# A change to a kernel

A Trainium2 kernel in Tile. Each change is traced through the code before it is run; then its result is given, and at the end why.

## The inputs

From the reference program:

~~~python
D_MODEL = 1024
BATCH = 1
SEQ = 256
DEPTH = 2
N_MIXERS = 2
HEAD_DIM = 64
NSA_HEADS = D_MODEL // HEAD_DIM
NSA_KV_GROUPS = 4
NSA_HEADS_PER_GROUP = NSA_HEADS // NSA_KV_GROUPS
CMP_BLOCK = 32
CMP_STRIDE = 16
CMP_HIDDEN = 256
SLC_BLOCK = 64
SLC_TOPK = 16
WINDOW = 512
Q_BLOCK = 128
N_BRANCHES = 3
NSA_Q_WIDTH = NSA_HEADS * HEAD_DIM
NSA_KV_WIDTH = NSA_KV_GROUPS * HEAD_DIM
NSA_PROJ = NSA_Q_WIDTH + 2 * N_BRANCHES * NSA_KV_WIDTH + N_BRANCHES * NSA_HEADS
ROPE_THETA = 500000.0
ROPE_DIM = HEAD_DIM // 4
RWKV_HEAD_SIZE = 64
RWKV_HEADS = D_MODEL // RWKV_HEAD_SIZE
DECAY_LORA = 64
AAA_LORA = 64
MV_LORA = 32
GATE_LORA = 160
D_FF = 4 * D_MODEL
N_NSA = (DEPTH + N_MIXERS - 1) // N_MIXERS
N_RWKV = DEPTH // N_MIXERS
N_VRES = max(N_RWKV - 1, 0)
NORM_EPS = 1e-5
GN_EPS = 64e-5
NEG_INF = -1e30
SEL_FORCE = 1e30
kernel_name = "nsa_rwkv7_hybrid_trunk"
~~~

The reference program's inputs, by name, type and shape:

~~~text
x: float32 [1, 256, 1024]
norm_mix: float32 [2, 1024]
norm_mlp: float32 [2, 1024]
norm_final: float32 [1024]
mlp_w1: float32 [2, 1024, 4096]
mlp_w2: float32 [2, 4096, 1024]
nsa_w_in: float32 [1, 1024, 2608]
nsa_cmp_pe_k: float32 [1, 32, 64]
nsa_cmp_w1_k: float32 [1, 2048, 256]
nsa_cmp_w2_k: float32 [1, 256, 64]
nsa_cmp_pe_v: float32 [1, 32, 64]
nsa_cmp_w1_v: float32 [1, 2048, 256]
nsa_cmp_w2_v: float32 [1, 256, 64]
nsa_w_out: float32 [1, 1024, 1024]
rwkv_x_mix: float32 [1, 6, 1024]
rwkv_w_rkv: float32 [1, 3, 1024, 1024]
rwkv_w0: float32 [1, 1024]
rwkv_w1: float32 [1, 1024, 64]
rwkv_w2: float32 [1, 64, 1024]
rwkv_a0: float32 [1, 1024]
rwkv_a1: float32 [1, 1024, 64]
rwkv_a2: float32 [1, 64, 1024]
rwkv_g1: float32 [1, 1024, 160]
rwkv_g2: float32 [1, 160, 1024]
rwkv_k_k: float32 [1, 1024]
rwkv_k_a: float32 [1, 1024]
rwkv_r_k: float32 [1, 1024]
rwkv_ln_w: float32 [1, 1024]
rwkv_ln_b: float32 [1, 1024]
rwkv_w_out: float32 [1, 1024, 1024]
rwkv_v0: float32 [0, 1024]
rwkv_v1: float32 [0, 1024, 32]
rwkv_v2: float32 [0, 32, 1024]
~~~

## The kernel

This version passes the check below. Parts that the changes do not touch are left out, as marked.

~~~python
from contextlib import ExitStack
import numpy as np
import concourse.bass as bass
import concourse.tile as tile
from concourse import mybir
from concourse._compat import with_exitstack
F32 = mybir.dt.float32
F32R = mybir.dt.float32r
AF = mybir.ActivationFunctionType
ALU = mybir.AluOpType
AX = mybir.AxisListType
PSUM = bass.MemoryType.PSUM
D = 1024
S = 256
NT = S // 128
KT = D // 128
DFF = 4 * D
H = 16
DH = 64
G = 4
NCMP = 15
EPS = 1e-5
GN_EPS = 64e-5
SCALE = DH ** -0.5
NEG = -1e30
KAPPA = -0.5 * float(np.exp(-0.5))
C = 64
NCH = S // C
(V_GN0, V_GM0, V_GN1, V_GM1, V_MR, V_MW, V_MK, V_MV, V_MA, V_MG,
 V_A0, V_KK, V_KA, V_RK) = range(14)
NV = 14
NSA_ORDER = ("K a0 h0 h1 l2 q0 q1 q2 q3 h2 G l3 T0 s0 a1 h3 s1 w0 H q4 q5 q6 q7 w1 "
             "C0 T1 s2 C1 s3 s4 P0 v0 v1 w2 P1 v2 s5 w3 s6 w4 v3 w5 v4 v5 w6 s7 v6 w7 v7").split()
LAG = 2
TAIL = 4
NF = DFF // 128
NPERM, NMID, NSLOT = 12, 18, 29
def _mlp_order():
    o, done = [], 0
    for f in range(NF):
        o.append((0, f))
        if f >= LAG and done < NF - TAIL:
            o.append((1, done))
            done += 1
    return o + [(1, f) for f in range(done, NF)]
# ... lines 46 to 83 left out
CONST, COFF = _consts()
def _chunk_b(w, k0, c0):
    return w[k0 * 128:(k0 + 2) * 128, c0:c0 + 512].reshape(2, 128, 512).transpose(1, 0, 2).reshape(128, 1024)
def _chunk_a(w, c0):
    return w[:, c0:c0 + 128].reshape(8, 128, 128).transpose(1, 0, 2).reshape(128, 1024)
def _head_order():
    return [(2 * gp + s) * 4 + hg for gp in range(2) for hg in range(4) for s in range(2)]
def _prepare(i):
    i = {k: np.asarray(v) for k, v in i.items()}
# ... lines 93 to 105 left out
    def mlp(l):
        w2s = i["mlp_w2"][l].reshape(NF, 128, D)
        for j, f in _mlp_order():
            ch.append(w2s[f] if j else _chunk_a(i["mlp_w1"][l], f * 128))
    mlp(0)
    rkv = i["rwkv_w_rkv"][0]
# ... lines 112 to 117 left out
    def ktile(w):
        return f(w.reshape(-1, 128, w.shape[1]).transpose(1, 0, 2).reshape(128, -1))
# ... lines 120 to 139 left out
_INS = ["wb", "x", "wg", "cw1k", "cw1v", "cw2", "vecs", "l1", "w2", "a2", "g2", "rows", "cst"]
@with_exitstack
def trunk(ctx: ExitStack, tc: tile.TileContext, wb, x_in, wg, cw1k, cw1v, cw2, vecs_in, l1, w2, a2, g2, rows,
          cst_in, out, stage=99, dbg=None):
    nc = tc.nc
    mm = nc.tensor.matmul
    act = nc.scalar.activation
    V = nc.vector
    P = nc.gpsimd
    cons = ctx.enter_context(tc.tile_pool(name="cons", bufs=1))
    wpool = ctx.enter_context(tc.tile_pool(name="wpool", bufs=1))
    ps = ctx.enter_context(tc.tile_pool(name="ps", bufs=4, space=PSUM))
    x = cons.tile([128, NT, D], F32, name="x")
    cst = cons.tile([128, CONST.shape[1]], F32, name="cst")
    vec = cons.tile([128, vecs_in.shape[1]], F32, name="vec")
    def load_x(t):
        for cb in range(2):
            nc.sync.dma_start(x[:, t, cb * 512:(cb + 1) * 512], x_in[:, t, cb * 512:(cb + 1) * 512])
# ... lines 158 to 160 left out
    def cc(name, **kw):
        o, n = COFF[name]
        a = cst[:, o:o + n]
        if kw:
            pat = kw.pop("pat")
            a = a.rearrange(pat, **kw)
        return a
    def vcol(v, k):
        return vec[:, v * KT + k:v * KT + k + 1]
    ident = cc("ident")
    neg_half = cons.tile([128, NT], F32, name="neg_half")
    P.memset(neg_half, -0.5)
    act(cons.tile([128, NT], F32, name="warm"), neg_half, AF.Copy)
    def pmm(shape, name):
        return ps.tile(shape, F32, tag="mm", name=name)
    def pacc(name, shape=(128, 512)):
        return ps.tile(list(shape), F32, tag="acc", name=name)
    wnext = [0]
    def wchunk(pattern=None, alloc=None, **dims):
        n = wnext[0]
        wnext[0] += 1
        st = wpool.tile([128, 1024], F32, tag="wst", bufs=4, name=f"wst{n}")
        nc.sync.dma_start(st, wb[n])
        alloc = alloc or (lambda tag: wpool.tile([128, 1024], F32R, tag=tag, bufs=5, name=f"{tag}{n}"))
# ... lines 185 to 187 left out
        V.tensor_tensor(wl, st, wh.bitcast(F32), op=ALU.subtract)
# ... lines 189 to 195 left out
    def big(shape, name, dt=F32, lim=NSLOT, hi=False):
        i = next((j for j in free if hi and j >= NMID), None) or next(j for j in free if j < lim)
        free.remove(i)
        t_ = (cons if i < NPERM else slot_pool[i < NMID]).tile(shape, dt, tag=f"s{i}", name=name)
        held[id(t_)] = (i, t_)
        return t_
    def done(*tiles):
        for t_ in tiles:
            if isinstance(t_, list):
                done(*t_)
            else:
                free.append(held.pop(id(t_))[0])
    def halves(name, dt=F32, n=S, lim=NSLOT, hi=False):
        return [big([128, 4, n], f"{name}{i}", dt, lim, hi) for i in range(2)]
    def kt(h, k, n=1):
        return h[k // 4][:, k % 4] if n == 1 else h[k // 4][:, k % 4:k % 4 + n]
    def mm3(o, lh, ll, rh, rl, first, last):
        mm(o, lh, rh, start=first, stop=False)
        mm(o, lh, rl, start=False, stop=False)
        return mm(o, ll, rh, start=False, stop=last)
    def mean_sq(name, pool, scr=None):
        ms = pool.tile([128, NT], F32, name=f"ms_{name}")
        if scr is None:
            scr = pool.tile([128, D], F32, tag="scr", bufs=1, name=f"scr_{name}")
        for t in range(NT):
            act(scr, x[:, t], AF.Square, accum_out=ms[:, t:t + 1])
        V.tensor_scalar(ms, ms, 1.0 / D, EPS, op0=ALU.mult, op1=ALU.add)
        return ms
    def rsqrt(ms, name, pool):
        r = pool.tile([128, ms.shape[1]], F32, name=f"rs_{name}")
        P.tensor_tensor(r, ms, neg_half[:, :ms.shape[1]], op=ALU.pow)
        return r
    last_split = [None, None]
    def after_split():
        es = ExitStack()
        for i_ in last_split:
            es.enter_context(tc.issue_after(i_.ins))
        return es
    def transposed_split(src, gv, h, l, t, name, cbs=(0, 1)):
        sl = slice(t * 128, (t + 1) * 128)
        for k in (4 * cb for cb in cbs):
            p = pmm([128, 4, 128], f"{name}p")
            for j in range(4):
                nc.tensor.transpose(p[:, j], src[:, t, (k + j) * 128:(k + j + 1) * 128], ident)
            for j in range(4):
                hh = kt(h, k + j)[:, sl]
                last_split[0] = act(hh, p[:, j], AF.Copy, scale=vcol(gv, k + j))
                last_split[1] = V.scalar_tensor_tensor(kt(l, k + j)[:, sl], p[:, j], vcol(gv, k + j), hh.bitcast(F32),
                                                       op0=ALU.mult, op1=ALU.subtract)
    def gemm_b(hT, lT, evac, ncols, ahead=None):
        for _ in gemm_parts(hT, lT, evac, ncols, ahead):
            pass
    def gemm_parts(hT, lT, evac, ncols, ahead=None):
        for cb in range(ncols // 512):
            acc = [pacc(f"acc{t}") for t in range(NT)]
            for kh in range(4):
                wh, wl = ahead.pop(0) if ahead else wchunk("p (k c) -> p k c", k=2)
                for t in range(NT):
                    for k in range(2):
# ... lines 255 to 262 left out
    def out_proj(hT, lT, name, after, tail=TAIL, hold=(), own=2):
# ... lines 264 to 266 left out
        def slot(tag):
            extra.append(big([128, 1024], f"{name}{tag}", F32R))
            return extra[-1]
        def part(kh, cb, t):
            if (kh, cb) not in wch:
                with ExitStack() as he:
                    for x_ in hold[min(len(wch), len(hold) - 1)] if hold else ():
                        he.enter_context(tc.issue_after(x_))
                    wch[kh, cb] = wchunk("p (k c) -> p k c", slot if len(wch) >= 8 - own else None, k=2)
            if (t, cb) not in acc:
                acc[t, cb] = pacc(f"{name}a{t}{cb}")
# ... lines 278 to 290 left out
        for t in range(NT):
            rest = sorted(od[-tail:], key=lambda o: (o[0] > 1 and o[1] + 1, o)) if t else od[-tail:]
            for i, (kh, cb) in enumerate(rest):
                part(kh, cb, t)
# ... lines 295 to 300 left out
    def mlp_input(gv, name):
        h, l = halves(f"{name}h", F32R, lim=NMID), halves(f"{name}l", F32R, lim=NMID)
        return (h, l), lambda t, cb: transposed_split(x, gv, h, l, t, name, (cb,))
    def mlp(hl, name, after, early=lambda: None):
        h, l = hl
        with tc.tile_pool(name=f"mlp{name}", bufs=1) as mp:
            r2 = mp.tile([128, NT], F32, name=f"r2{name}")
            acc = [[pacc(f"mo{t}{cb}") for cb in range(2)] for t in range(NT)]
            qq, w2 = {}, {}
            def second(f, t, cbs=(0, 1)):
                qh, ql = qq[f]
                if f not in w2:
                  with after_split() if f < 2 else ExitStack():
                    w2[f] = wchunk(alloc=(lambda tag: mp.tile([128, 1024], F32R, name=f"t{tag}{f}")) if f >= NF - TAIL else None)
                w2h, w2l = w2[f]
                sl = slice(t * 128, (t + 1) * 128)
                for cb in cbs:
                    cs = slice(cb * 512, (cb + 1) * 512)
                    m_ = mm3(acc[t][cb], qh[:, sl], ql[:, sl], w2h[:, cs], w2l[:, cs], f == 0, f == NF - 1)
                return m_
            for j, f in _mlp_order():
# ... lines 322 to 324 left out
                elif not j:
                    with after_split() if f in (2, 3) else ExitStack():
                        w1h, w1l = wchunk("p (k c) -> p k c", k=8)
                    pu = pmm([128, S], "mu")
                    for k in range(KT):
                        mm3(pu, w1h[:, k], w1l[:, k], kt(h, k), kt(l, k), k == 0, k == KT - 1)
                    r = mp.tile([128, S], F32, name="mr", bufs=3)
                    act(r, pu, AF.Relu)
                    q = mp.tile([128, S], F32, name="mq", bufs=3)
                    act(q, r, AF.Square)
                    qh = mp.tile([128, S], F32R, name="mqh", bufs=TAIL + 2)
                    act(qh, q, AF.Copy)
                    ql = mp.tile([128, S], F32R, name="mql", bufs=TAIL + 2)
# ... lines 338 to 348 left out
            for t in range(NT):
                for cbs in ((0,), (1,)) if t else ((0, 1),):
                    with tc.issue_after(m_.ins) if t else ExitStack():
                        for f in range(NF - TAIL, NF):
                            m_ = second(f, t, cbs)
# ... lines 354 to 357 left out
    def nsa():
        with ExitStack() as es:
            pool = es.enter_context(tc.tile_pool(name="nsa", bufs=1))
            kc = [big([128, 2 * G, 2, DH], f"kc{t}") for t in range(NT)]
            ks = pool.tile([128, NT, 512], F32, name="ks")
            kw = pool.tile([128, NT, 512], F32, name="kw")
            q = pool.tile([128, NT, D], F32, name="q")
            gate = pool.tile([128, NT, 3, H], F32, name="gate")
            cosd = cc("cosd", pat="p (t d) -> p t d", t=NT)
            sind = cc("sind", pat="p (t d) -> p t d", t=NT)
            def rope(a, t, n):
                v = a[:, :n * DH].rearrange("p (h d) -> p h d", d=DH)
                u1 = pool.tile([128, n, 16], F32, tag="rope1", bufs=2, name="rope1")
                u2 = pool.tile([128, n, 16], F32, tag="rope2", bufs=2, name="rope2")
                c_ = cosd[:, t][:, None, :].to_broadcast([128, n, 16])
                V.tensor_tensor(u1, v[:, :, :16], c_, op=ALU.mult)
                V.tensor_tensor(u2[:, :, :8], v[:, :, 8:16], sind[:, t, :8][:, None, :].to_broadcast([128, n, 8]), op=ALU.mult)
                V.tensor_tensor(u2[:, :, 8:], v[:, :, :8], sind[:, t, 8:][:, None, :].to_broadcast([128, n, 8]), op=ALU.mult)
                V.tensor_tensor(v[:, :, :16], u1, u2, op=ALU.add)
            h, l = halves("n0h", F32R), halves("n0l", F32R)
            transposed_split(x, V_GN0, h, l, 0, "n0")
            ahead = [wchunk("p (k c) -> p k c", k=2)]
            load_x(1)
            transposed_split(x, V_GN0, h, l, 1, "n0")
            nc.sync.dma_start(cst[:, 128:], cst_in[:, 128:])
            with after_split():
                ms = mean_sq("n0", pool)
            rstd = rsqrt(ms, "n0", pool)
            def evac(cb, t, p):
                if cb == 0:
                    act(kc[t], p.rearrange("p (h d) -> p h d", d=DH)[:, :, None, :].to_broadcast([128, 2 * G, 2, DH]),
                        AF.Copy, scale=rstd[:, t:t + 1])
                    rope(kc[t].rearrange("p h a d -> p (h a d)"), t, 2 * G)
                    return
                dst = (None, ks[:, t], kw[:, t], q[:, t, :512], q[:, t, 512:])[cb]
                act(dst, p, AF.Copy, scale=rstd[:, t:t + 1])
                if cb < 3:
                    rope(dst, t, G)
                else:
                    rope(dst, t, 8)
            hT, lT = (lambda k, sl: kt(h, k)[:, sl]), (lambda k, sl: kt(l, k)[:, sl])
            gemm_b(hT, lT, evac, 1024, ahead)
            ahead += [wchunk("p (k c) -> p k c", k=2) for _ in range(4)]
            wgt = pool.tile([128, KT, 48], F32, name="wgt")
            nc.sync.dma_start(wgt, wg.rearrange("p (k c) -> p k c", k=KT))
            wgh = pool.tile([128, KT, 48], F32R, name="wgh")
            act(wgh, wgt, AF.Copy)
            wgl = pool.tile([128, KT, 48], F32R, name="wgl")
            V.tensor_tensor(wgl, wgt, wgh.bitcast(F32), op=ALU.subtract)
            def gates():
                pg = pmm([128, S], "pg")
                for k in range(KT):
                    mm3(pg[:48], wgh[:, k], wgl[:, k], kt(h, k), kt(l, k), k == 0, k == KT - 1)
                gT = pool.tile([128, S], F32, name="gT")
                act(gT[:48], pg[:48], AF.Copy)
                pg = pmm([128, NT, 48], "pgT")
                for t in range(NT):
                    nc.tensor.transpose(pg[:, t], gT[:48, t * 128:(t + 1) * 128], ident[:48, :48])
                hr = pool.tile([128, NT], F32, name="hr")
                V.tensor_scalar(hr, rstd, 0.5, None, op0=ALU.mult)
                for t in range(NT):
                    act(gate[:, t].rearrange("p b h -> p (b h)"), pg[:, t], AF.Tanh, scale=hr[:, t:t + 1])
                V.tensor_scalar(gate, gate, 0.5, 0.5, op0=ALU.mult, op1=ALU.add)
            kcb = pool.tile([128, 2, 32], F32, name="kcb")
            vcr = pool.tile([128, 2, 2, DH], F32, name="vcr")
            P.memset(kcb, 0.0)
            cp = pool
            w2t = cp.tile([128, 2, 2, DH], F32, name="w2t")
            nc.sync.dma_start(w2t, cw2.rearrange("p (a k d) -> p a k d", a=2, k=2))
            w1t, flat = [[], []], []
            def load_w1(i):
                for a, w1d in enumerate((cw1k, cw1v)):
                    w1t[a].append(cp.tile([128, 4, 256], F32, tag="w1t", bufs=4, name=f"w1t{a}{i}"))
                    nc.sync.dma_start(w1t[a][i], w1d[:, i * 1024:(i + 1) * 1024].rearrange("p (m c) -> p m c", m=4))
            load_w1(0)
            load_w1(1)
            for a in range(2):
                src = big([128, G, S], f"src{a}")
                for g in range(0, G, 2):
                    p = pmm([128, 2, S], "srcp")
                    for j in range(2):
                        for t in range(NT):
                            nc.tensor.transpose(p[:, j, t * 128:(t + 1) * 128],
                                                kc[t][:, a * G + g + j].rearrange("p a d -> p (a d)"), ident)
                    act(src[:64, g:g + 2, :], p[:64], AF.Copy)
                    V.tensor_copy(src[64:, g:g + 2, :S - 1], p[64:, :, 1:])
                fl = big([128, 16, G, 16], f"flat{a}")
                P.memset(fl[:, :, :, NCMP:], 0.0)
                flat.append(fl)
                for g in range(G):
                    sv = src[:, g, :]
                    s_ap = bass.AP(tensor=sv.tensor, offset=sv.offset, ap=[sv.ap[0], [2, 16], [16, NCMP]])
                    pe_ = vec[:, NV * KT + 16 * a:NV * KT + 16 * a + 16]
                    V.tensor_tensor(fl[:, :, g, :NCMP], s_ap, pe_[:, :, None].to_broadcast([128, 16, NCMP]), op=ALU.add)
                done(src)
            done(kc)
            gemm_b(hT, lT, lambda cb, t, p: evac(cb + 2, t, p), 512, ahead)
            ph = []
            def hidden(ms_):
                if not ph:
                    ph.append(pmm([128, 256], "ph"))
                for m in ms_:
                    for a in range(2):
                        mm(ph[0][a * 64:a * 64 + 64], flat[a][:, m].rearrange("p g n -> p (g n)"), w1t[a][m // 4][:, m % 4],
                           start=m == 0, stop=m == 15)
            u = cp.tile([128, 256], F32, name="gu")
            y = cp.tile([128, 256], F32, name="gy")
            def gelu():
                act(u, ph[0], AF.Copy)
                V.tensor_tensor(y, u, u, op=ALU.mult)
                V.tensor_scalar(y, y, 0.044715, 1.0, op0=ALU.mult, op1=ALU.add)
                V.tensor_tensor(y, y, u, op=ALU.mult)
                act(y, y, AF.Tanh, scale=float(np.sqrt(2.0 / np.pi)))
                V.tensor_scalar(y, y, 0.5, 0.5, op0=ALU.mult, op1=ALU.add)
                V.tensor_tensor(y, y, u, op=ALU.mult)
            hids = cp.tile([128, 2, 2, G, 16], F32, name="hids")
            ind2 = cc("ind2")
            def blocks():
                pht = pmm([128, 2, 128], "pht")
                for j in range(2):
                    nc.tensor.transpose(pht[:, j], y[:, j * 128:(j + 1) * 128], ident)
                V.tensor_copy(hids.rearrange("p j a g n -> p j (a g n)"), pht)
                hid = [hids[:, :, a] for a in range(2)]
                pk = pmm([128, G, 16], "pk")
                for s in range(2):
                    for j in range(2):
                        mm(pk[s * 64:(s + 1) * 64].rearrange("p g n -> p (g n)"), w2t[:, 0, j], hid[0][:, j].rearrange("p g n -> p (g n)"), start=j == 0, stop=j == 1)
                for s in range(2):
                    V.tensor_copy(kcb[s * 64:(s + 1) * 64, :, s * 16:(s + 1) * 16],
                                  pk[s * 64:(s + 1) * 64].rearrange("p (a b) n -> p a b n", b=2)[:, :, s, :])
                for gp in range(2):
                    hr_ = cp.tile([128, 2, 4, 32], F32, name="hrep", bufs=2)
                    V.tensor_copy(hr_, hid[1][:, :, 2 * gp:2 * gp + 2, :].rearrange("p j a n -> p j (a n)")[:, :, None, :]
                                  .to_broadcast([128, 2, 4, 32]))
                    pv = pmm([128, DH], "pv")
                    for j in range(2):
                        mm(pv, hr_[:, j].rearrange("p h n -> p (h n)"), w2t[:, 1, j], start=j == 0, stop=j == 1)
                    for s in range(2):
                        V.tensor_scalar(vcr[:, gp, s], pv, ind2[:, s:s + 1], None, op0=ALU.mult)
            att = es.enter_context(tc.tile_pool(name="att", bufs=1))
            qT, kT = [], []
            def keys():
                for gp in range(2):
                    kT.append(big([128, 2, 2, S], f"kT{gp}"))
                    for s in range(2):
                        P.memset(kT[gp][(1 - s) * 64:(2 - s) * 64, s], 0.0)
                    p = pmm([128, 2, S], "kTp")
                    for b, kk in enumerate((ks, kw)):
                        for t in range(NT):
                            nc.tensor.transpose(p[:, b, t * 128:(t + 1) * 128], kk[:, t, gp * 128:(gp + 1) * 128], ident)
                    for s in range(2):
                        V.tensor_copy(kT[gp][s * 64:(s + 1) * 64, s], p[s * 64:(s + 1) * 64])
            def queries(i):
                qT.append(big([128, 4, S], f"qT{i}"))
                for k in range(4 * i, 4 * i + 4, 2):
                    p = pmm([128, 2, S], "qTp")
                    for j in range(2):
                        for t in range(NT):
                            nc.tensor.transpose(p[:, j, t * 128:(t + 1) * 128], q[:, t, (k + j) * 128:(k + j + 1) * 128], ident)
                    act(qT[i][:, k % 4:k % 4 + 2], p, AF.Copy)
            cm = cc("cmask")
            oh, ol = [], []
            def scores(pr):
                gp, hg = divmod(pr, 4)
                st = att.tile([128, 3, 2, 2, 2], F32, name="st", bufs=3)
                es_ = []
                S0s = pmm([128, 2, 2, 128], "S0")
                for s in range(2):
                    S0 = S0s[:, s]
                    mm(S0, qT[gp][:, hg, 0:128], kT[gp][:, s, :, :128], start=True, stop=True)
                    S1 = pmm([128, 2, S], "S1")
                    mm(S1, qT[gp][:, hg, 128:256], kT[gp][:, s], start=True, stop=True)
                    e0 = att.tile([128, 2, 128], F32, name="e0", bufs=5)
                    e1 = att.tile([128, 2, S], F32, name="e1", bufs=5)
                    for t, e, p, m in ((0, e0, S0, cm[:, 128:]), (1, e1, S1, cm)):
                        for b in range(2):
                            V.tensor_tensor_reduce(out=e[:, b], in0=p[:, b], in1=m, op0=ALU.add, op1=ALU.min, scale=-SCALE,
                                                   scalar=3.0e38, accum_out=st[:, 0, s, t, b:b + 1])
                    for t, e in ((0, e0), (1, e1)):
                        for b in range(2):
                            act(e[:, b], e[:, b], AF.Exp, scale=-1.0, bias=st[:, 0, s, t, b:b + 1],
                                accum_out=st[:, 1, s, t, b:b + 1])
                    es_.append((e0, e1))
                V.reciprocal(st[:, 2], st[:, 1])
                for s in range(2):
                    V.tensor_tensor(st[:, 2, s], st[:, 2, s], gate[:, :, 1:3, 2 * pr + s], op=ALU.mult)
                return st, es_
            def weigh(pr, st, es_):
                pt0 = []
                p1 = pacc("p1").rearrange("p (s b q) -> p s b q", s=2, b=2)
                for s in range(2):
                    e0, e1 = es_[s]
                    for t, e in ((0, e0), (1, e1)):
                        for b in range(2):
                            V.tensor_scalar(e[:, b], e[:, b], st[:, 2, s, t, b:b + 1], None, op0=ALU.mult)
                    p0 = pacc("p0").rearrange("p (b q) -> p b q", b=2)
                    for b in range(2):
                        nc.tensor.transpose(p0[:, b, :128], e0[:, b], ident)
                        nc.tensor.transpose(p0[:, b, 128:], e1[:, b, :128], ident)
                        nc.tensor.transpose(p1[:, s, b], e1[:, b, 128:], ident)
                    pt = att.tile([128, 2, S], F32, name="pt0", bufs=4)
                    act(pt, p0, AF.Copy)
                    pt0.append(pt)
                pt1 = att.tile([128, 2, 2, 128], F32, name="pt1", bufs=2)
                V.tensor_copy(pt1, p1)
                return pt0, pt1
            def values(pr, pt0, pt1):
                gp, hg = divmod(pr, 4)
                po = pacc("po")
                mm(po[:, :S], vcr[hg * 32:(hg + 1) * 32, gp].rearrange("p s d -> p (s d)"),
                   pcT[hg * 32:(hg + 1) * 32, gp, :], start=True, stop=False)
                for b, vv in enumerate((ks, kw)):
                    for s in range(2):
                        vs = slice(256 + (2 * gp + s) * DH, 256 + (2 * gp + s + 1) * DH)
                        mm(po[s * 64:(s + 1) * 64, :S], vv[:, 0, vs], pt0[s][:, b], start=False, stop=False)
                    for s in range(2):
                        vs = slice(256 + (2 * gp + s) * DH, 256 + (2 * gp + s + 1) * DH)
                        mm(po[s * 64:(s + 1) * 64, 128:S], vv[:, 1, vs], pt1[:, s, b], start=False, stop=b == 1)
                act(kt(oh, pr), po[:, :S], AF.Copy)
                V.tensor_tensor(kt(ol, pr), po[:, :S], kt(oh, pr).bitcast(F32), op=ALU.subtract)
            pcT = att.tile([128, 2, S], F32, name="pcT")
            cneg = cc("cneg", pat="p (t n) -> p t n", t=NT)
            cval = cc("cvalid", pat="p (t n) -> p t n", t=NT)
            ce = [None, None]
            def compressed_scores(gp):
                sc = pmm([128, NT, 8, 16], "sc")
                for t in range(NT):
                    for j in range(4):
                        mm(sc[:, t, 2 * j:2 * j + 2].rearrange("p a n -> p (a n)"), qT[gp][:, j, t * 128:(t + 1) * 128],
                           kcb[:, gp], start=True, stop=True)
                ce[gp] = att.tile([128, NT, 8, 16], F32, name=f"ce{gp}")
                for t in range(NT):
                    V.tensor_tensor(ce[gp][:, t], sc[:, t], cneg[:, t][:, None, :].to_broadcast([128, 8, 16]), op=ALU.add)
            def compressed(gp):
                e = ce[gp]
                st = att.tile([128, 2, NT, 8], F32, name=f"cst_{gp}")
                V.tensor_reduce(st[:, 0], e, axis=AX.X, op=ALU.max)
                V.tensor_tensor(e, e, st[:, 0][:, :, :, None].to_broadcast([128, NT, 8, 16]), op=ALU.subtract)
                act(e, e, AF.Exp, scale=SCALE)
                V.tensor_reduce(st[:, 1], e, axis=AX.X, op=ALU.add)
                V.reciprocal(st[:, 1], st[:, 1])
                V.tensor_tensor(st[:, 1], st[:, 1], gate[:, :, 0, gp * 8:gp * 8 + 8], op=ALU.mult)
                V.tensor_tensor(e, e, st[:, 1][:, :, :, None].to_broadcast([128, NT, 8, 16]), op=ALU.mult)
                for t in range(NT):
                    V.tensor_tensor(e[:, t], e[:, t], cval[:, t][:, None, :].to_broadcast([128, 8, 16]), op=ALU.mult)
                p = pacc("pcp", [128, NT, 128])
                for t in range(NT):
                    nc.tensor.transpose(p[:, t], e[:, t].rearrange("p h n -> p (h n)"), ident)
                V.tensor_copy(pcT[:, gp], p.rearrange("p t q -> p (t q)"))
            sc_, we_ = {}, {}
            for o in NSA_ORDER:
                i = int(o[1:] or 0)
                if o[0] == "q":
                    if i % 4 == 0:
                        part = gemm_parts(hT, lT, lambda cb, t, p, n=i // 4: evac(3 + n, t, p), 512, ahead)
                    next(part)
                    if i == 7:
                        done(h, l)
                elif o[0] == "a":
                    ahead += [wchunk("p (k c) -> p k c", k=2) for _ in range(4)]
                elif o[0] == "l":
                    load_w1(i)
                elif o[0] == "h":
                    hidden(range(4 * i, 4 * i + 4))
                    if i == 3:
                        done(flat)
                        gelu()
                elif o[0] == "H":
                    blocks()
                elif o[0] == "G":
                    gates()
                elif o[0] == "K":
                    keys()
                elif o[0] == "T":
                    queries(i)
                elif o[0] == "C":
                    compressed_scores(i)
                elif o[0] == "P":
                    compressed(i)
                elif o[0] == "s":
                    sc_[i] = scores(i)
                elif o[0] == "w":
                    we_[i] = weigh(i, *sc_.pop(i))
                elif o[0] == "v":
                    if not oh:
                        oh, ol = halves("oh", F32R), halves("ol", F32R)
                    values(i, *we_.pop(i))
            done(qT, kT)
            hl, after = mlp_input(V_GM0, "m0")
            for _ in out_proj(lambda k, sl: kt(oh, k)[:, sl], lambda k, sl: kt(ol, k)[:, sl], "no", after):
                pass
            done(oh, ol)
            return hl
    def rwkv_weights():
        l1a = big([128, KT, 2, 64], "l1a")
        nc.sync.dma_start(l1a.rearrange("p k v c -> p (k v c)"), l1[:, :KT * 128])
        g1 = [big([128, 4, 160], f"g1{i}") for i in range(2)]
        for i in range(2):
            nc.sync.dma_start(g1[i], l1[:, KT * 128 + i * 640:KT * 128 + (i + 1) * 640].rearrange("p (k c) -> p k c", k=4))
        m1a = big([128, KT, 2, 64], "m1a")
        for i, v_ in enumerate((V_MW, V_MA)):
            V.tensor_tensor(m1a[:, :, i], l1a[:, :, i], vec[:, v_ * KT:v_ * KT + KT][:, :, None].to_broadcast([128, KT, 64]), op=ALU.mult)
# ... lines 660 to 663 left out
    def rwkv_input(wts):
# ... lines 665 to 671 left out
        ms = cons.tile([128, NT, 2], F32, name="rms")
        rs = cons.tile([128, NT], F32, name="rrs")
# ... lines 674 to 676 left out
        def lora(t):
            sl, s1 = slice(t * 128, (t + 1) * 128), slice(t * 128 + 1, (t + 1) * 128 + 1)
            for k in range(KT):
                mm(lo["pl"][:, sl], l1a[:, k].rearrange("p v c -> p (v c)"), kt(hn, k)[:, s1], start=k == 0, stop=False)
                mm(lo["pl"][:, sl], m1a[:, k].rearrange("p v c -> p (v c)"), kt(dx, k)[:, sl], start=False, stop=k == KT - 1)
        def lora_g(t):
            sl, s1 = slice(t * 128, (t + 1) * 128), slice(t * 128 + 1, (t + 1) * 128 + 1)
            for k in range(KT):
                mm(lo["pg"][:, t], kt(hn, k)[:, s1], kt(g1, k), start=k == 0, stop=False)
                mm(lo["pg"][:, t], kt(dx, k)[:, sl], kt(m1g, k), start=False, stop=k == KT - 1)
        def after(t, cb_):
# ... lines 688 to 692 left out
            for cb in range(2):
                cs = slice(cb * 512, (cb + 1) * 512)
                act(xs[t][:, cs], x[:, t, cs], AF.Square, scale=1.0 / 32, accum_out=ms[:, t, cb:cb + 1])
            V.scalar_tensor_tensor(rs[:, t:t + 1], ms[:, t, 0:1], EPS, ms[:, t, 1:2], op0=ALU.add, op1=ALU.add)
            P.tensor_tensor(rs[:, t:t + 1], rs[:, t:t + 1], neg_half[:, 0:1], op=ALU.pow)
            act(xs[t][:, :512], x[:, t, :512], AF.Copy, scale=rs[:, t:t + 1])
            V.tensor_scalar(xs[t][:, 512:], x[:, t, 512:], rs[:, t:t + 1], None, op0=ALU.mult)
            o = t * 128
            for i in range(2):
                p = pmm([128, 4, 128], "hnp")
                for j in range(4):
                    nc.tensor.transpose(p[:, j], xs[t][:, (4 * i + j) * 128:(4 * i + j + 1) * 128], ident)
# ... lines 705 to 715 left out
    def mixed_split(hd, v, h, l, k, t=None):
        hn, dx = hd
        nk, sl = (2, slice(0, S)) if t is None else (4, slice(t * 128, (t + 1) * 128))
        n = sl.stop - sl.start
        xi = cons.tile([128, nk, n], F32, tag="xi", bufs=2, name="xi")
        for j in range(nk):
            V.scalar_tensor_tensor(xi[:, j], kt(dx, k + j)[:, sl], vcol(v, k + j), kt(hn, k + j)[:, sl.start + 1:sl.stop + 1],
                                   op0=ALU.mult, op1=ALU.add)
        hh, ll = kt(h, k, nk)[:, :, sl], kt(l, k, nk)[:, :, sl]
        act(hh, xi, AF.Copy)
        V.tensor_tensor(ll, xi, hh.bitcast(F32), op=ALU.subtract)
    def rwkv(inp):
        hn, dx, xkh, xkl, w2t, a2t, lo = inp
        with ExitStack() as es:
            pool = es.enter_context(tc.tile_pool(name="rw", bufs=1))
            sms = ExitStack()
            sm = sms.enter_context(tc.tile_pool(name="rw1", bufs=1))
            slot_pool[0] = pool
            free.extend(range(NMID, NSLOT))
            hk = pool.tile([128, 3, KT], F32, name="hk")
# ... lines 736 to 738 left out
            rki = pool.tile([128, KT, H], F32, name="rki")
# ... lines 740 to 744 left out
            def split(v, name):
                h, l = halves(name + "h", F32R), halves(name + "l", F32R)
                for k in range(0, KT, 2):
                    mixed_split((hn, dx), v, h, l, k)
                return h, l
            wa = sm.tile([128, 2, S], F32, name="wa")
# ... lines 751 to 755 left out
            for t in range(NT):
                for cb in range(2):
                    cs = slice(cb * 512, (cb + 1) * 512)
                    p = pacc("pz")
                    mm(p, wT[:, t * 128:(t + 1) * 128], w2t[:, cs], start=True, stop=True)
                    act(ld[t][:, cs], p, AF.Tanh, scale=0.5)
                    V.tensor_scalar(ld[t][:, cs], ld[t][:, cs], KAPPA, KAPPA, op0=ALU.mult, op1=ALU.add)
            done(w2t)
            gT = pool.tile([128, 2, S], F32, name="gT")
            gs = sm.tile([128, NT, 160], F32, tag="gs", bufs=1, name="gs")
# ... lines 766 to 773 left out
            def gemm_a(hT, lT, evac):
                for f in range(KT):
                    wh, wl = wchunk("p (k c) -> p k c", k=8)
                    p = pmm([128, S], "pa")
                    for k in range(KT):
                        mm3(p, wh[:, k], wl[:, k], kt(hT, k), kt(lT, k), k == 0, k == KT - 1)
                    evac(f, p)
# ... lines 781 to 786 left out
            AR = [big([128, 2, NCH, 2, C], f"AR{i}") for i in range(4)]
            BK = [big([128, 2, NCH, 2, C], f"BK{i}") for i in range(4)]
            kh = halves("kh")
            E = [big([128, 4, NCH, C + 1], f"E{i}") for i in range(2)]
            rr = halves("rr")
            rn = pool.tile([128, 32], F32, name="rn")
            rnB = pool.tile([128, 32], F32, name="rnB")
            F = pool.tile([128, NCH - 1, KT], F32, name="F")
            cen = cc("cen")
            par = cc("par")
            def rows_of(k):
                return slice(0, 64) if k < 4 else slice(64, 128)
            def four(a):
                return a.rearrange("p (c t) -> p c t", c=NCH)
            pn = pacc("pn", [128, NCH, 4, 2])
            def key_tile(k):
                kk, th1 = kt(kr, k), sm.tile([128, S], F32, tag="th1", bufs=2, name="th1")
                th = sm.tile([128, S], F32, tag="th", bufs=2, name="th")
                pa = pacc("pa2", [128, S])
                mm(pa, a2t[64:, k * 128:(k + 1) * 128], aT[64:], start=True, stop=True)
                act(th, pa, AF.Tanh, scale=0.5, bias=hk[:, 0, k:k + 1])
                pc = pacc("pc", [128, NT, 2, C + 1])
                for t in range(NT):
                    mm(pc[:, t].rearrange("p c t -> p (c t)"), ld[t][:, k * 128:(k + 1) * 128], cen, start=True, stop=True)
                e_ = kt(E, k)
                act(e_, pc.rearrange("p a c t -> p (a c) t"), AF.Exp)
                Ei = sm.tile([128, NCH, C + 1], F32, tag="Ei", bufs=2, name="Ei")
                act(Ei, pc.rearrange("p a c t -> p (a c) t"), AF.Exp, scale=-1.0)
                sq = sm.tile([128, S], F32, tag="sq", bufs=2, name="sq")
                act(sq, kk, AF.Square, scale=vcol(V_KK, k))
                for c in range(NCH):
                    mm(pn[rows_of(k), c, k % 4], sq[:, c * C:(c + 1) * C], par, start=True, stop=True)
                iB = k // 4
                bk, ar = BK[k // 2][:, k % 2], AR[k // 2][:, k % 2]
# ... lines 821 to 827 left out
            LB = big([128, 32, 32], "LB")
            LO = big([128, 32, 32], "LO")
            def low_blocks(k0):
                r0 = rows_of(k0).start
                for s in range(2):
                    rs = slice(s * 64, (s + 1) * 64)
                    p = pacc("pL", [128, NCH, 2, C])
                    for c in range(NCH):
                        for j in range(2):
                            mm(p[rows_of(k0), c, j], BK[k0 // 2][rs, j, c, k0 // 4], AR[k0 // 2][rs, j, c, 0], start=True, stop=True)
                    def out_(t_, r_):
                        return t_[r_].rearrange("p (c k s) t -> p c k s t", c=NCH, k=4)[:, :, k0 % 4:k0 % 4 + 2, s]
# ... lines 840 to 857 left out
            sm = es.enter_context(tc.tile_pool(name="rw2", bufs=1))
# ... lines 859 to 865 left out
            VS = [big([128, H, DH], f"VS{c}") for c in range(NCH)]
            def v_evac(cb, t, p):
                act(vt[t][:, cb * 512:(cb + 1) * 512], p, AF.Copy)
                for c in range(2):
                    nc.scalar.dma_start(VS[2 * t + c][rows_of(4 - 4 * cb), 8 * cb:8 * cb + 8].rearrange("p h d -> p (h d)"),
                                        vt[t][64 * c:64 * c + 64, cb * 512:(cb + 1) * 512])
                    P.memset(VS[2 * t + c][rows_of(4 * cb), 8 * cb:8 * cb + 8], 0.0)
# ... lines 873 to 875 left out
            def products(c, at_once=False):
                M = [big([128, KT, 2 * C], f"M{c}{i}", hi=True) for i in range(2)]
                def step(s, k0):
                    rs = slice(s * 64, (s + 1) * 64)
                    p = pacc("pM", [128, 4, 2 * C])
                    for j in range(4):
                        k = k0 + j
                        mm(p[:, j], BK[k // 2][rs, k % 2, c].rearrange("p a s -> p (a s)"),
                           AR[k // 2][rs, k % 2, c].rearrange("p a s -> p (a s)"), start=True, stop=True)
                    V.tensor_tensor(M[s][:, k0:k0 + 4], p, mmask[:, None, :].to_broadcast([128, 4, 2 * C]), op=ALU.mult)
                steps = [(lambda s=s, k0=k0: step(s, k0)) for k0 in range(0, KT, 4) for s in range(2)]
# ... lines 887 to 891 left out
            gw = [wpool.tile([128, 1024], F32, tag="wst", bufs=4, name=f"gw{i}") for i in range(2)]
            nc.sync.dma_start(gw[0], g2[:128])
            nc.sync.dma_start(gw[1][:32], g2[128:])
            def gate_gemm(t):
                sl = slice(t * 128, (t + 1) * 128)
                for cb in range(2):
                    cs = slice(cb * 512, (cb + 1) * 512)
                    p = pacc("pg2")
                    mm(p, gT[:, 0, sl], gw[0][:, cs], start=True, stop=False)
                    mm(p, gT[:32, 1, sl], gw[1][:32, cs], start=False, stop=True)
                    act(g[t][:, cs], p, AF.Copy)
            def key_rows(c):
                for k0 in range(0, KT, 4):
                    p = pacc("pKB", [128, 4, 128])
                    for j in range(4):
                        nc.tensor.transpose(p[:, j], BK[(k0 + j) // 2][:, j % 2, c].rearrange("p a s -> p (a s)"), ident)
                    act(KB[c][:, 2 * k0:2 * k0 + 8].rearrange("p h d -> p (h d)"), p.rearrange("p a b -> p (a b)"), AF.Copy)
            Ms = {0: products(0, True)[0]}
            gate_gemm(0)
            V.transpose(Lb.rearrange("p s t -> p t s"), LB.rearrange("p h t -> p t h"))
            V.tensor_tensor(Lb, Lb, rnB[:, None, :].to_broadcast([128, 32, 32]), op=ALU.mult)
            done(LB)
            KB = [big([128, H, DH], f"KB{c}") for c in range(2)]
            for i in range(31):
                n, m_ = i + 1, 31 - i
                for a in (slice(0, n // 2), slice(n // 2, n)) if n > 4 else (slice(0, n),):
                    sh = [128, a.stop - a.start, m_]
                    V.tensor_tensor(pd[:, a, :m_], Tb[:, a, i][:, :, None].to_broadcast(sh),
                                    Lb[:, i, n:][:, None, :].to_broadcast(sh), op=ALU.mult)
                for a in (slice(0, n // 2), slice(n // 2, n)) if n > 4 else (slice(0, n),):
                    V.tensor_tensor(Tb[:, a, n:], Tb[:, a, n:], pd[:, a, :m_], op=ALU.add)
            done(pd, Lb)
            KB.append(big([128, H, DH], "KB2"))
            TT = sm.tile([128, 32, C], F32, name="TT")
            V.transpose(T1.rearrange("p h s -> p s h"), Tb)
# ... lines 927 to 938 left out
            for r0, bl in jn:
                r1, r2 = slice(r0, r0 + 32), slice(r0 + 32, r0 + 64)
                pU = pmm([128, 16, 32], "pU")
                for j in range(bl.start, bl.stop):
                    mm(pU[r2, j - bl.start], LO[r1, j], T1[r1, j], start=True, stop=True)
                first = act(T1[r2, bl], pU[r2], AF.Copy)
            bon = pool.tile([128, NT, H], F32, name="bon")
            bonT = sm.tile([16, S], F32, name="bonT")
            pb = pacc("pb", [128, S])
            for i, (r0, bl) in enumerate(jn):
                r1, r2 = slice(r0, r0 + 32), slice(r0 + 32, r0 + 64)
                pT = pmm([128, 16, 32], "pT")
                for j in range(bl.start, bl.stop):
                    t_ = mm(pT[r1, j - bl.start], T1[r2, j], TT[r2, j, 32:], start=True, stop=True)
                V.tensor_copy(TT[r1, bl, 32:], pT[r1])
                with tc.issue_after(t_.ins):
# ... lines 955 to 963 left out
            def gates():
                rowt = [big([128, D], f"rowt{j}") for j in range(2)]
                for j in range(2):
                    nc.scalar.dma_start(rowt[j], bass.AP(tensor=rows.tensor, offset=rows.offset + (1 + j) * D, ap=[[0, 128], [1, D]]))
                for t in range(NT):
                    bg = vt[t].rearrange("p (h d) -> p h d", d=DH)
                    P.tensor_tensor(bg, bg, bon[:, t][:, :, None].to_broadcast([128, H, DH]), op=ALU.mult)
                    P.tensor_tensor(vt[t], vt[t], rowt[1], op=ALU.add)
                    P.tensor_tensor(vt[t], vt[t], g[t], op=ALU.mult)
                    P.tensor_tensor(g[t], g[t], rowt[0], op=ALU.mult)
                done(rowt)
# ... lines 975 to 979 left out
            Zt = sm.tile([128, 4, 4, DH], F32, name="Zt")
            P.memset(Zt, 0.0)
            gst = sm.tile([128, NT, H], F32, name="gst")
# ... lines 983 to 985 left out
            def groups(c):
                for k0 in (0, 4):
                    for s in range(2):
                        yield (s, range(k0, k0 + 4), slice(k0, k0 + 4), slice(s * 64, (s + 1) * 64), rows_of(k0),
                               VS[c].rearrange("p (k s) d -> p k s d", s=2)[:, :, s], St[c % 3][:, s])
            def right_sides(c, M):
                for i, (s, kr_, ks_, rs, bs, vs, S0) in enumerate(groups(c)):
                    pz = pmm([128, 4, DH], "pZ")
                    for j, k in enumerate(kr_):
                        mm(pz[bs, j], M[s][:, k, :C], vs[:, k], start=True, stop=c == 0)
                        if c:
                            mm(pz[bs, j], AR[k // 2][:, k % 2, c, 0], S0[:, k], start=False, stop=True)
                    act(Zt[bs, i], pz[bs], AF.Copy)
            def solve(c):
                for i, (s, kr_, ks_, rs, bs, vs, S0) in enumerate(groups(c)):
                    pq = pmm([128, 4, DH], "pQ")
                    for j, k in enumerate(kr_):
                        mm(pq[bs, j], TT[:, c * 8 + 2 * (k % 4) + s], Zt[:, i, j], start=True, stop=True)
                    act(vs[bs, ks_], pq[bs], AF.Copy)
            def next_state(c):
                S0, S1 = St[c % 3], St[(c + 1) % 3]
                for k0 in (0, 4):
                    ks_ = slice(k0, k0 + 4)
                    pS = pmm([128, 4, DH], "pS")
                    if c:
                        mm(pS, ident, whole[:, c % 2, ks_], start=True, stop=False)
                    for s in range(2):
                        for j in range(4):
                            h = 2 * (k0 + j) + s
                            mm(pS[s * 64:s * 64 + 64, j], KB[c][:, h], VS[c][:, h], start=c == 0, stop=c == 0 or j == 3)
                    for s in range(2):
                        rs = slice(s * 64, s * 64 + 64)
                        st_done[c] = V.tensor_tensor(S1[rs, s, ks_], pS[rs], F[rs, c, ks_][:, :, None].to_broadcast([64, 4, DH]), op=ALU.mult)
                    if c < NCH - 2:
                        V.tensor_tensor(whole[:, (c + 1) % 2, ks_], pS, F[:, c, ks_][:, :, None].to_broadcast([128, 4, DH]), op=ALU.mult)
                done(KB[c])
            def output(c, M, y_):
                for s, kr_, ks_, rs, bs, vs, S0 in groups(c):
                    py = pacc("pY", [128, 4, DH])
                    yb = slice(64 * (c % 2), 64 * (c % 2) + 64)
                    for j, k in enumerate(kr_):
                        mm(py[yb, j], M[s][:, k, C:], vs[:, k], start=True, stop=c == 0)
                        if c:
                            mm(py[yb, j], AR[k // 2][:, k % 2, c, 1], S0[:, k], start=False, stop=True)
                    act(y_[yb].rearrange("p (k s d) -> p k s d", s=2, d=DH)[:, ks_, s], py[yb], AF.Copy)
                done(M, VS[c])
# ... lines 1032 to 1055 left out
            def more(c):
                Ms[c], steps = products(c)
                for f in steps:
                    f()
                if c == NCH - 1:
                    done(BK)
            def out_of(c):
                if c % 2 == 0:
                    y.append(big([128, D], f"y{c // 2}"))
                output(c, Ms[c], y[c // 2])
            for o in "Z0 M1 Q0 S0 Y0 Z1 Q1 M3 S1 M2 Y1 Z2 G Q2 S2 N0 Z3 Q3 Y2 Y3".split():
                if o[0] == "N":
                    oh, ol = halves("yTh", F32R, hi=True), halves("yTl", F32R, hi=True)
                    hl, after = mlp_input(V_GM1, "m1")
                    out = out_proj(lambda k, sl: kt(oh, k)[:, sl], lambda k, sl: kt(ol, k)[:, sl], "ro", after, tail=8, own=3, hold=[(first.ins,)] * 2 + [(first.ins, st_done[0].ins)])
                    next(out)
                    group_norm(0, y[0])
                elif o == "G":
                    gates()
                else:
                    c = int(o[1])
                    {"M": more, "Z": lambda c: right_sides(c, Ms[c]), "Q": solve, "S": next_state, "Y": out_of}[o[0]](c)
# ... lines 1078 to 1085 left out
    def final():
        gf = big([128, D], "gf")
        P.dma_start(gf, bass.AP(tensor=rows.tensor, offset=rows.offset, ap=[[0, 128], [1, D]]))
        scr = big([128, D], "scrf")
        xg = [big([128, D], f"xg{t}") for t in range(NT)]
        ms = cons.tile([128, NT, 2], F32, name="fms")
        rs = cons.tile([128, NT], F32, name="frs")
        def after(t, cb):
            cs = slice(cb * 512, (cb + 1) * 512)
            act(scr[:, cs], x[:, t, cs], AF.Square, accum_out=ms[:, t, cb:cb + 1])
            V.tensor_tensor(xg[t][:, cs], x[:, t, cs], gf[:, cs], op=ALU.mult)
            r = rs[:, t:t + 1]
            if not cb:
                V.tensor_scalar(ms[:, t, 0:1], ms[:, t, 0:1], 1.0 / D, EPS, op0=ALU.mult, op1=ALU.add)
# ... lines 1100 to 1108 left out
    slot_pool[1] = ctx.enter_context(tc.tile_pool(name="mid", bufs=1))
    free.extend(range(NPERM, NMID))
    wts, got = [], []
    def then():
        r, after = rwkv_input(wts[0])
        got.append(r)
        return after
    if stage >= 3:
        mlp(hl, "0", then, lambda: wts.append(rwkv_weights()))
    if stage >= 4:
        hl = rwkv(got[0])
    if stage >= 9:
        mlp(hl, "1", final)
    else:
        if stage >= 5:
            mlp(hl, "1", lambda: lambda t, cb: None)
        for t in range(NT):
            nc.sync.dma_start(out[:, t], x[:, t])
_OUT = [128, NT, D]
def kernel(**inputs):
    import concourse.bacc as _bacc
    from concourse.bass_utils import run_bass_kernel_spmd as _run
    arrays = _prepare(inputs)
    nc = _bacc.Bacc("TRN2", target_bir_lowering=False, num_devices=1)
    args = [nc.dram_tensor(f"in_{n}_dram", arrays[n].shape, F32, kind="ExternalInput").ap() for n in _INS]
    out = nc.dram_tensor("out_0_dram", _OUT, F32, kind="ExternalOutput").ap()
    with tile.TileContext(nc, schedule_with_timeline_sim=True) as tc:
        trunk(tc, *args, out)
    r = _run(nc, [{f"in_{n}_dram": arrays[n] for n in _INS}], core_ids=[0])
    y = r.results[0]["out_0_dram"]
    return np.ascontiguousarray(y.transpose(1, 0, 2)).reshape(1, S, D)
~~~

## The check

Each version is built for the chip and then run in the instruction-level simulator with its race detector on. The run must end, and the outputs must be finite and agree with the reference within bounds. A version can fail by a data race, a semaphore race, a deadlock, NaN or inf, wrong values, a read of memory that it has not written, or a refusal by the build. The simulator fills memory that was never written with NaN and refuses most reads of bytes that still belong to an earlier tile. Tile gives a tile its slot at its first write; tiles of one tag take their slots in the order in which the code first writes them, while other ready work may be reordered; a deadlock over slots is found when the kernel is built.

## Change 1, to the kernel above

~~~diff
--- before.py
+++ after.py
@@ -498,15 +498,12 @@
             qT, kT = [], []
             def keys():
                 for gp in range(2):
-                    kT.append(big([128, 2, 2, S], f"kT{gp}"))
-                    for s in range(2):
-                        P.memset(kT[gp][(1 - s) * 64:(2 - s) * 64, s], 0.0)
+                    kT.append(big([128, 2, S], f"kT{gp}"))
                     p = pmm([128, 2, S], "kTp")
                     for b, kk in enumerate((ks, kw)):
                         for t in range(NT):
                             nc.tensor.transpose(p[:, b, t * 128:(t + 1) * 128], kk[:, t, gp * 128:(gp + 1) * 128], ident)
-                    for s in range(2):
-                        V.tensor_copy(kT[gp][s * 64:(s + 1) * 64, s], p[s * 64:(s + 1) * 64])
+                    V.tensor_copy(kT[gp], p)
             def queries(i):
                 qT.append(big([128, 4, S], f"qT{i}"))
                 for k in range(4 * i, 4 * i + 4, 2):
@@ -521,12 +518,16 @@
                 gp, hg = divmod(pr, 4)
                 st = att.tile([128, 3, 2, 2, 2], F32, name="st", bufs=3)
                 es_ = []
-                S0s = pmm([128, 2, 2, 128], "S0")
+                S0s = [pmm([128, 2, 128], "S0") for _ in range(2)]
+                S1s = [pmm([128, 2, S], "S1") for _ in range(2)]
+                for s, t in ((0, 0), (1, 1), (0, 1), (1, 0)):
+                    rs = slice(s * 64, (s + 1) * 64)
+                    if t:
+                        mm(S1s[s], qT[gp][rs, hg, 128:256], kT[gp][rs], start=True, stop=True)
+                    else:
+                        mm(S0s[s], qT[gp][rs, hg, 0:128], kT[gp][rs, :, :128], start=True, stop=True)
                 for s in range(2):
-                    S0 = S0s[:, s]
-                    mm(S0, qT[gp][:, hg, 0:128], kT[gp][:, s, :, :128], start=True, stop=True)
-                    S1 = pmm([128, 2, S], "S1")
-                    mm(S1, qT[gp][:, hg, 128:256], kT[gp][:, s], start=True, stop=True)
+                    S0, S1 = S0s[s], S1s[s]
                     e0 = att.tile([128, 2, 128], F32, name="e0", bufs=5)
                     e1 = att.tile([128, 2, S], F32, name="e1", bufs=5)
                     for t, e, p, m in ((0, e0, S0, cm[:, 128:]), (1, e1, S1, cm)):
~~~

### Trace

**Step 1. The hunks.**
- Hunk 1, `keys()`: `kT{gp}` shrinks from `[128, 2, 2, S]` to `[128, 2, S]`. The two GpSimd memsets go. The two half-partition copies become one `V.tensor_copy(kT[gp], p)` out of the `kTp` PSUM tile (tag `mm`).
- Hunk 2, `scores()`: the single `S0s` tile `[128, 2, 2, 128]` becomes two `S0` tiles `[128, 2, 128]`, and both `S1` tiles `[128, 2, S]` are declared up front. All four use tag `mm`, pool `ps`, `bufs=4`. The four matmuls contract over 64 partitions `rs`, in the order (s,t) = (0,0), (1,1), (0,1), (1,0).

**Step 2. Is every byte of the new `kT` written before it is read?** `p` is `[128, 2, 256]` fp32, 2048 bytes per partition, one bank. The transposes write `p[:, b, t*128:(t+1)*128]` for b = 0, 1 and t = 0, 1, so all 512 columns on all 128 partitions. The copy has equal shapes on both sides and one PSUM input on VectorE. `kT[gp]` is 2 KiB per partition instead of 4 KiB, fully written by that copy. `NSA_ORDER` begins with `K`, ahead of `s0`. The only readers of `kT` in the printed code are the matmuls in `scores`, and `done(qT, kT)` still receives a list of tiles. No unwritten byte is read.

**Step 3. What leaves with the memsets?** They were the first write of the `kT` slot and ordered the score matmuls after GpSimd. The copy is now the first write, so it carries the wait for the slot's earlier tile, and the matmuls depend on it by read-after-write. The `big` call is at the same place, so the `free` list runs as before.

**Step 4. Are the values the same?** Partition r of `kT[gp]` holds column `gp*128 + r` of `ks` (b=0) or `kw` (b=1): group `2gp` on 0..63, group `2gp+1` on 64..127. Before, slice s held rows `s*64..s*64+63` and zeros elsewhere, so the 128-row contraction equalled the sum over those 64 rows. Now that sum is taken directly.
- pr=0: gp=0, hg=0. (0,0): `qT[0][0:64, 0, 0:128]` against `kT[0][0:64, :, :128]`, output `[128, 2, 128]`, 256 columns. (1,1): `qT[0][64:128, 0, 128:256]` against `kT[0][64:128]`, 512 columns.
- pr=5: gp=1, hg=1, tiles `qT[1]`, `kT[1]`; `T1` comes before `s4` in the order.
- pr=7: gp=1, hg=3, the last index of the 4 in `qT[1]`.

The consumers take `S0s[s]`, `S1s[s]` with shapes `[128, 2, 128]` and `[128, 2, 256]`, as `p[:, b]` needs. The dropped terms were products with zero, so the scores agree up to summation rounding.

**Step 5. Are the operands legal?** The Trainium skill, "TensorE: Matmul & The Clock Gate", says the tile's row position follows the start partition of both SBUF operands and must be 0, 32, 64 or 96, and the column position follows the output's start. Here both operands share `rs`, start 0 or 64, K = 64, M = 128, output from partition 0. N is 256 or 512 fp32, within one bank. The moving pattern `kT[gp][rs, :, :128]` is steps [256, 2], [1, 128] inside a 512-element row. Each matmul has `start=True, stop=True` on a tile of its own, so no written-bits of an open group are cleared.

**Step 6. Do two row tiles write one bank at once?** The Trainium skill, "PSUM — Partial Sum Buffer", warns that TensorE writes from different row tiles into one bank collide, and that software must keep them apart. Queue order is not enough there. The sequence is:
1. rows 0..63 into `S0s[0]`
2. rows 64..127 into `S1s[1]`
3. rows 0..63 into `S1s[0]`
4. rows 64..127 into `S0s[1]`

Had `S0s` stayed one tile, writes 1 and 4 would share a bank. The line `S0s = [pmm([128, 2, 128], "S0") for _ in range(2)]` gives each its own tile, padded to a bank. The first read of any of them comes after all four in code, and each holds its slot until its reads finish, so they sit in distinct banks.

**Step 7. Can a bank be reused across row tiles without order?** Across calls, for example `s2` then `C1` then `s3 s4`, a slot passes from a 64-row tile to another matmul. With back-to-back `s3 s4`, the four slots of s3 go to the four tiles of s4, possibly with the other row half. A slot is handed on only after its tile's release, which depends on all accessors: the two `tensor_tensor_reduce` reads, which themselves wait on the matmul's completion. So matmul, VectorE read, next matmul form a semaphore chain. Neighbouring TensorE work in `weigh` and `values` writes tag `acc`, the other four banks. The 32-row matmul on `vcr` into `po` is unchanged code.

**Step 8. Can four tiles on four `mm` slots deadlock?** `scores` needed three slots and now takes four. First writes go in the order `S0s[0]`, `S1s[1]`, `S1s[0]`, `S0s[1]`. The question is whether an older `mm` tile needs later code to be released.
- `ph` is first written at `h0` and last read by `act(u, ph[0], AF.Copy)` in `gelu()` at `h3`. The order reads `T0 s0 a1 h3 s1`, so during `s0` only three slots are free.
- `gemm_parts` accumulates in `pacc`, tag `acc`. Its inner lines are left out.
- `pg`, `qTp`, `kTp`, `sc`, `pht`, `pk`, `pv` are read within their own functions.

**Step 9. Following `s0` with three slots.** `S0s[0]`, `S1s[1]`, `S1s[0]` take the three. `S0s[1]` has to wait for a release. The s=0 reads need only `S0s[0]`, `S1s[0]`, `cm`, a slot of `st` (first of 3) and of `e0`, `e1` (first of 5). None depends on the fourth matmul. VectorE runs `tensor_tensor_reduce` on `S0s[0]` for b = 0, 1, the tile is released, and `S0s[1]` takes that bank after the wait. The s=1 reads come later on VectorE and need `S0s[1]`, which by then can be written. The tag order also holds: `e0` for s=0 precedes `e0` for s=1. No cycle forms. This corrects step 6 for `s0`: `S0s[1]` shares a bank with an earlier tile in time, ordered through the VectorE reads as in step 7.

**Step 10. Later calls and the `e` slots.** From `s1` on all four slots can free. `e0`/`e1` have 5 slots with two per call; `s1 w0`, `s2 s3 s4 ... w2` are unchanged. At `s4`, s2 and s3 hold four, s=0 takes the fifth, and s=1 waits for `w2`. `S0s[1]` and `S1s[1]` then hold two `mm` slots, as `S0s` and the second `S1` did before. `P0`, `v0`, `v1`, `w2` use only `pacc`, so `w2` needs no `mm` slot and frees the `e` tiles.

**Step 11. Forecast.** No fault was found in values, coverage or operand rules. The riskiest new access is the pair of row tiles writing PSUM concurrently, closed by the two list lines that give each matmul its own tile. Next is the four-tile demand at `s0` while `ph` is held, closed by the s=0 reads depending only on writes 1 and 3. The version should pass; the remaining doubt is a slot deadlock at build.

Verdict before the run: it passes the check (chance of passing: 85 in 100).

### Result

The version passed the check. It also gave the right result on a Trainium2 chip.

## Why change 1 passed

A near version failed with a data race:

~~~text
PsumBankConflict: PSUM bank conflict (core 0): PE WRITE(S0_668) and the earlier PE WRITE(S0_668) both use PSUM bank 0, partitions 0-31, and nothing orders them: the earlier instruction is PE instruction #299 and engine PE is only synchronized with PE instructions through #294. PSUM collision: two Tensor Engine matmuls from different row tiles (stationary operands at SBUF partitions 0 and 64, tiling mode 64x128) write the same PSUM bank quadrant (partitions 0-127 and 0-127) without ordering. The PE array runs different row tiles of one tiling mode concurrently; on trn2 this is NRT error 1004 (PSUM_COLLISION) at 4 or more fp32 columns per matmul and silently wrong sums at 1-2 columns.
[cut]
~~~

From that version to this one:

~~~diff
--- before.py
+++ after.py
@@ -519,5 +519,5 @@
                 st = att.tile([128, 3, 2, 2, 2], F32, name="st", bufs=3)
                 es_ = []
-                S0s = pmm([128, 2, 2, 128], "S0")
+                S0s = [pmm([128, 2, 128], "S0") for _ in range(2)]
                 S1s = [pmm([128, 2, S], "S1") for _ in range(2)]
                 for s, t in ((0, 0), (1, 1), (0, 1), (1, 0)):
@@ -526,7 +526,7 @@
                         mm(S1s[s], qT[gp][rs, hg, 128:256], kT[gp][rs], start=True, stop=True)
                     else:
-                        mm(S0s[:, s], qT[gp][rs, hg, 0:128], kT[gp][rs, :, :128], start=True, stop=True)
+                        mm(S0s[s], qT[gp][rs, hg, 0:128], kT[gp][rs, :, :128], start=True, stop=True)
                 for s in range(2):
-                    S0, S1 = S0s[:, s], S1s[s]
+                    S0, S1 = S0s[s], S1s[s]
                     e0 = att.tile([128, 2, 128], F32, name="e0", bufs=5)
                     e1 = att.tile([128, 2, S], F32, name="e1", bufs=5)
~~~

The danger lies in the score matmuls. They now contract over `rs = slice(s * 64, (s + 1) * 64)`, so s=0 and s=1 are different row tiles. In the earlier kernel both `S0s[:, s]` writes shared one bank safely, because the zero-padded `kT` let every matmul use all 128 rows from partition 0, a single row tile, where queue order suffices.

The rule is in the Trainium skill, "PSUM — Partial Sum Buffer": different row tiles must not write one bank at once, and software must separate them. The message states the same rule.

The line `S0s = [pmm([128, 2, 128], "S0") for _ in range(2)]` keeps it, with `mm(S0s[s], ...)`: each row tile writes its own tile, padded to a bank, and a reused slot waits for the reads of its earlier tile.

The near version kept `S0s = pmm([128, 2, 2, 128], "S0")`, 512 fp32 columns, one bank, and wrote `S0s[:, s]` from both halves. The message names two PE writes of `S0_668` in bank 0 with stationary operands at partitions 0 and 64, tiling mode 64x128. These are the (0,0) and (1,0) matmuls, the only two that write that tile; the two `S1s` matmuls between them gave no ordering. At 256 columns each, the message predicts error 1004 on trn2; no chip run of that version is shown.

The trace in hindsight. The forecast was right. Step 6 decided it: "Had `S0s` stayed one tile, writes 1 and 4 would share a bank" is the near version's failure. One claim is false: step 6's "so they sit in distinct banks" does not hold for `s0`, as step 9 itself corrects, because in code order `ph` still holds one of the four `mm` slots there; the verdict does not rest on it, since a reused bank is ordered by its reads. Step 8 noted that the inner lines of `gemm_parts` are left out and took only its `pacc` line. Step 9 assumed the scheduler would place the s=0 reads ahead of the fourth matmul. The pass settles the slot deadlock doubt of steps 8, 9 and 11, and the chip result supports the operand rules of step 5.

To carry over. When a change turns full-height matmuls on zero-padded operands into 64-row matmuls starting at partitions 0 and 64, check that each row tile writes a PSUM tile of its own, since disjoint columns of one bank still collide. Then recount the tag's slots against tiles still held at that point.
